# A change to a kernel

A Trainium2 kernel in raw Bass. Each change is traced through the code before it is run; then its result is given, and at the end why.

## The inputs

From the reference program:

~~~python
D_MODEL = 1024
BATCH = 1
SEQ = 512
DEPTH = 1
CONV_CH = D_MODEL
CONV_WIDTH = 31
N_HEADS = 16
HEAD_DIM = 64
ATTN_DIM = N_HEADS * HEAD_DIM
DILATION_GROUPS = ((128, 1), (512, 4), (2048, 16))
ATTN_BLOCK = 128
D_FF = 2816
FFN_CONV_WIDTH = 3
EPS = 1e-6
SPLITS = (2 * CONV_CH, 2 * CONV_CH + ATTN_DIM, 2 * CONV_CH + 2 * ATTN_DIM, 2 * CONV_CH + 3 * ATTN_DIM)
IN_COLS = 2 * CONV_CH + 3 * ATTN_DIM + 2 * D_MODEL
DEPTH_2 = 2
CHUNK = 64
Q_BLOCK = 128
N_MIXERS = 3
HEAD_DIM_2 = D_MODEL // N_HEADS
INNER = N_HEADS * HEAD_DIM_2
IDX_HEADS = 8
IDX_DIM = 64
TOPK_MAX = 256
DIFF_HEADS = N_HEADS // 2
DIFF_DIM = HEAD_DIM_2
ROPE_THETA = 10000.0
LN_EPS = 1e-5
RMS_EPS = 1e-5
ALPHA = (2.0 * DEPTH_2) ** 0.25
BETA = (8.0 * DEPTH_2) ** -0.25
A_IN = 4 * INNER + IDX_HEADS * IDX_DIM + IDX_HEADS + IDX_DIM
B_IN = 4 * INNER
C_IN = 4 * INNER
_drawn_inputs = setup_inputs
def setup_inputs(seed=0):
    out = dict(first_inputs(seed))
    for name, value in second_inputs(seed + 1).items():
        if name != "x":
            out[name + "_2"] = value
    return out
def setup_inputs(seed=0):
    import zlib
    import numpy as np
    out = dict(_drawn_inputs(seed))
    spreads = {}
    factors = {'gate_b': 8.0, 'conv_b': 3.847, 'q_norm_g': 3.914, 'k_norm_g': 3.407, 'ffn_conv_b': 3.867}
    for name, (base, spread) in spreads.items():
        noise = np.random.default_rng([zlib.crc32(name.encode()), seed]).standard_normal(out[name].shape)
        drawn = base * np.exp(spread * noise) if base else spread * noise
        out[name] = __import__('jax').numpy.asarray(drawn.astype(out[name].dtype))
    for name, factor in factors.items():
        out[name] = (out[name] * factor).astype(out[name].dtype)
    return out
~~~

## The kernel

This version passes the check below. Parts that the changes do not touch are left out, as marked.

~~~python
from contextlib import ExitStack
import concourse.bass as bass
import numpy as np
from concourse import mybir
F32 = mybir.dt.float32
F32R = mybir.dt.float32r
ALU = mybir.AluOpType
ACT = mybir.ActivationFunctionType
AX = mybir.AxisListType
P = 128
SEQ = 512
TT = SEQ // P
D = 1024
KT = D // P
HEADS = 16
HD = 64
PAIRS = HEADS // 2
CW = 31
# ... lines 19 to 29 left out
BIG = 1e30
MARK = -3e38
CREDIT = 8
SCORE_BANK, TURN_BANK, SLAB_BANK, OUT_BANK = ((0, 1), (2, 3)), (4, 5), 6, 7
CONV_STEPS = KT * CW
PHASES = [
    ("glu", 2 * KT), ("qkv", 20), ("early", 4), ("v_tail", 4), ("conv_out", 8), ("gates", 12), ("attn_out", 8), ("w_out", 8),
    ("up", 2 * FT), ("down", FT), ("idx", 5), ("q2", 8), ("kv2", 16), ("g2", 8), ("out_a", 8),
    ("qk_b", 2), ("v_b", 8), ("stick", 3 * PAIRS - 2), ("out_b", 8),
]
SLAB0, _n = {}, 0
for _name, _count in PHASES:
    SLAB0[_name] = _n
    _n += _count
SLABS = _n
SLAB_END = {name: SLAB0[name] + count for name, count in PHASES}
TILES = [
    ("glu", 16), ("qkv", 20), ("early", 4), ("v_tail", 4), ("conv_out", 8), ("gates", 12), ("attn_out", 8), ("w_out", 8),
    ("up", 2 * FT), ("down", 8), ("idx", 6), ("q2", 8), ("x_idx", 5), ("kv2", 16), ("g2", 8), ("out_a", 8),
    ("qk_b", 2), ("v_b", 8), ("stick", 3 * PAIRS - 2), ("out_b", 8),
]
TILE0, _n = {}, 8
for _name, _count in TILES:
    TILE0[_name] = _n
    _n += _count
PHASE_SLABS = dict(PHASES)
ACT_NEGATED = range(SLOTS, SLAB_END["early"])
X0, X_TURNS, X_FREE = {}, {}, {}
_hi = _turn = 0
for _name, _turned, _after in [("n1", 1, None), ("mix", 0, "gates"), ("n2", 1, "w_out"),
                               ("n3", 1, "up"), ("n4", 1, "g2")]:
    X0[_name], X_TURNS[_name] = _hi, _turn
    X_FREE[_name] = SLAB_END[_after] if _after else 0
    _hi += KT
    _turn += KT * _turned
A_EARLY, B_EARLY = 4, 2
A_FILL = 2 * [[2, 2, 0, 2], [2, 0, 2, 2], [0, 2, 2, 0]] + [[2, 2, 0, 2], [2, 0, 0, 0]] + [[4, 4]]
B_FILL = [[1, 1, 1, 1], [0, 1, 1, 1], [1, 0, 1, 1], [1, 1, 0, 1], [1, 1, 1, 0], [1, 1, 1, 1], [0, 0, 1, 0], [0, 1, 0, 0]] + [[2, 0]]
def quarters(fill, first):
    at, out = 4 * first, {}
    for i, row in enumerate(fill):
        for q, n in enumerate(row):
            out[i, q] = [((at + m) // 4, (at + m) % 4) for m in range(n)]
            at += n
    return out, at // 4
A_QUARTERS, A_SLABS = quarters(A_FILL, 0)
B_QUARTERS, B_SLABS = quarters(B_FILL, B_EARLY)
A_GATES = [(0, 0), (1, 4), (0, 1), (0, 2), (1, 5), (0, 3), (0, 4), (1, 6), (0, 5), (0, 6), (1, 7), (0, 7)]
assert A_SLABS == 16 - A_EARLY == len(A_GATES) and B_SLABS == 8
def slabs_done(table, i, q):
    return [n for n, part in table[i, q] if part == 3]
PROB_AT = [0, P, 3 * P, 6 * P]
PT_BLOCKS = 13
MB_AT = {1: 0, 2: 256, 3: 640}
MB_W = 1152
STICK_FILL = 6 * [[4, 4, 0, 4]] + [[4, 4, 0, 0], [4, 2, 0, 2]]
STICK_QUARTERS, STICK_SLABS = quarters(STICK_FILL, 0)
assert STICK_SLABS == 3 * PAIRS - 2
CONSTS = dict(ident=P, ones=P, dist=SEQ, nlnw=SEQ, slopes=HEADS, chunk=P, nbig=P,
              cos=TT * 32, sin=TT * 32)
SMALL = dict(ln_g=KT, ln_b=KT, g1=KT, gate_b=2 * KT, conv_b=KT, conv_g=KT, qg=1, kg=1, g2=KT, conv_w=KT * CW,
             fw=2 * FT * FCW, fb=2 * FT)
def columns(widths):
    at, out = 0, {}
    for name, w in widths.items():
        out[name] = slice(at, at + w)
        at += w
    return out, at
C_AT, C_W = columns(CONSTS)
S_AT, S_W = columns(SMALL)
def program(nc, x, wstream, consts, small, lnv, out):
    with ExitStack() as ctx:
        def fixed(name, shape, dt=F32):
            return ctx.enter_context(nc.sbuf_tensor(name, shape, dt))
        sems = {}
        def sem(name):
            if name not in sems:
                sems[name] = ctx.enter_context(nc.semaphore(name))
            return sems[name]
        PSUM = ctx.enter_context(nc.psum_tensor("PSUM", [P, 8, SEQ], F32))
        W_HI = fixed("W_HI", [P, SLOTS, SLAB], F32R)
        W_LO = fixed("W_LO", [P, SLOTS, SLAB], F32R)
        X_HI = fixed("X_HI", [P, KT, SEQ], F32R)
        X_LO = fixed("X_LO", [P, KT, SEQ], F32R)
        GATE_A = fixed("GATE_A", [P, KT, SEQ])
        GATE_B = fixed("GATE_B", [P, KT, SEQ])
        CONST = fixed("CONST", [P, C_W])
        SMALLS = fixed("SMALLS", [P, S_W])
        zero = fixed("zero", [P, 1])
        eps = fixed("eps", [P, 1])
        warm = fixed("warm", [P, 1])
        half_gate_b = fixed("half_gate_b", [P, 2 * KT])
        row_ms = fixed("row_sums", [P, 2 * TT])
        qscale = fixed("qscale", [P, 1])
        X_SCALED = GATE_B[:, :, :].rearrange("p k s -> p (k s)").rearrange("p (t d) -> p t d", t=TT)
        RESIDUAL = GATE_B[:, :, :].rearrange("p k s -> p (k s)").rearrange("p (t d) -> p t d", t=TT)
        X_TOKENS = GATE_A[:, :, :].rearrange("p k s -> p (k s)").rearrange("p (t d) -> p t d", t=TT)
        scope = ExitStack()
        def tmp(name, shape, dt=F32):
            return scope.enter_context(nc.sbuf_tensor(name, shape, dt))
        with nc.sbuf_tensor("O_HI", [P, TT, D], F32R) as O_HI:
            with nc.sbuf_tensor("O_LO", [P, TT, D], F32R) as O_LO:
                pass
        QKV = tmp("QKV", [P, 3, TT, D])
        with nc.sbuf_tensor("HEAD_BIAS", [P, 2, SEQ], F32) as HEAD_BIAS:
            pass
        with nc.sbuf_tensor("TRIANGLE", [P, 2, P], F32R) as TRIANGLE:
            with nc.sbuf_tensor("REST_EVEN", [P, 2, 3 * P], F32) as REST_EVEN:
                pass
        MASK = tmp("MASK", [P, MB_W])
        conv = scope.enter_context(ExitStack())
        with nc.sbuf_tensor("CONV_IN", [P, KT, SEQ + CW - 1], F32) as CONV_IN:
            pass
        CONV_LO = conv.enter_context(nc.sbuf_tensor("CONV_LO", [P, KT, SEQ], F32R))
        conv.enter_context(nc.sbuf_tensor("pad", [P, KT, CW - 1], F32))
        CONV = conv.enter_context(nc.sbuf_tensor("CONV", [P, KT, SEQ], F32))
        CONV_ROOT = conv.enter_context(nc.sbuf_tensor("CONV_ROOT", [P, 2, SEQ], F32))
        head_ms = conv.enter_context(nc.sbuf_tensor("head_ms", [P, 2 * TT, HEADS], F32))
        QK_SQ = conv.enter_context(nc.sbuf_tensor("QK_SQ", [P, 2, D], F32))
        CONV_HI = conv.enter_context(nc.sbuf_tensor("CONV_HI", [P, KT, SEQ], F32R))
        CONV_SQ = CONV_IN[:, :, 0:SEQ]
        conv.close()
        att = scope.enter_context(ExitStack())
        def attention_buffer(name, shape, dt=F32):
            return att.enter_context(nc.sbuf_tensor(name, shape, dt))
        QK_HI = attention_buffer("QK_HI", [P, 2, 2, SEQ], F32R)
        QK_LO = attention_buffer("QK_LO", [P, 2, 2, SEQ], F32R)
        V_HI = attention_buffer("V_HI", [P, TT, 2, P], F32R)
        V_LO = attention_buffer("V_LO", [P, TT, 2, P], F32R)
        PROBS = attention_buffer("PROBS", [P, 2, 10 * P])
        PT_HI = attention_buffer("PT_HI", [P, 2, PT_BLOCKS, P], F32R)
        PT_LO = attention_buffer("PT_LO", [P, 2, PT_BLOCKS, P], F32R)
        soft_stats = attention_buffer("soft_stats", [P, 3, TT, 2])
        INVERSE = attention_buffer("INVERSE", [P, SEQ])
        GATE_TANH = attention_buffer("GATE_TANH", [P, 1, SEQ])
        att.close()
        ix = scope.enter_context(ExitStack())
        def index_buffer(name, shape, dt=F32):
            return ix.enter_context(nc.sbuf_tensor(name, shape, dt))
        INDEX_Q = index_buffer("INDEX_Q", [P, TT, SEQ])
        INDEX_KW = index_buffer("INDEX_KW", [P, TT, IH + HD])
        INDEX_KW_T = index_buffer("INDEX_KW_T", [P, SEQ])
        INDEX_K = index_buffer("INDEX_K", [P, TT, P])
        INDEX_Q_T = index_buffer("INDEX_Q_T", [P, TT, SEQ])
        INDEX_K_T = index_buffer("INDEX_K_T", [P, SEQ])
        INDEX_RELU = index_buffer("INDEX_RELU", [P, 4, SEQ])
        ROPE_COS = index_buffer("ROPE_COS", [P, 2, D])
        ROPE_SIN = index_buffer("ROPE_SIN", [P, 2, D])
        INDEX_W = index_buffer("INDEX_W", [P, TT, IH])
        LARGEST = index_buffer("LARGEST", [P, 4, 8])
        ix.close()
        stick = scope.enter_context(ExitStack())
        def stick_buffer(name, shape, dt=F32):
            return stick.enter_context(nc.sbuf_tensor(name, shape, dt))
        STICK_QK_HI = stick_buffer("STICK_QK_HI", [P, 2, 2, SEQ], F32R)
        STICK_QK_LO = stick_buffer("STICK_QK_LO", [P, 2, 2, SEQ], F32R)
        STICK_V_HI = stick_buffer("STICK_V_HI", [P, TT, 2, P], F32R)
        STICK_V_LO = stick_buffer("STICK_V_LO", [P, TT, 2, P], F32R)
        TAKEN = stick_buffer("TAKEN", [P, 2, 10 * P])
        REST_ODD = stick_buffer("REST_ODD", [P, 2, SEQ])
        with nc.sbuf_tensor("NORM_GAINS", [P, 2, D], F32) as NORM_GAINS:
            pass
# ... lines 192 to 198 left out
        FFN_HI = ffn.enter_context(nc.sbuf_tensor("FFN_HI", [P, FT, SEQ], F32R))
        FFN_LO = ffn.enter_context(nc.sbuf_tensor("FFN_LO", [P, FT, SEQ], F32R))
# ... lines 201 to 218 left out
        def o_part(k):
            return slice(k * P, (k + 1) * P)
# ... lines 221 to 225 left out
        def cst(name):
            return CONST[:, C_AT[name]]
        def sml(name):
            return SMALLS[:, S_AT[name]]
        ident = cst("ident")
# ... lines 231 to 247 left out
        def _(sp):
# ... lines 249 to 254 left out
            for t in range(TT):
                parts = 2 if t == TT - 1 else 1
                for n in range(parts):
                    c = slice(n * D // parts, (n + 1) * D // parts)
# ... lines 259 to 282 left out
        def _(pe):
# ... lines 284 to 289 left out
            def transpose_x(name, src, ready):
                for t in range(TT):
                    pe.wait_ge(*ready(t))
                    for k in range(KT):
                        mm = pe.transpose(PSUM[:, k, t * P:(t + 1) * P], src[:, t, k * P:(k + 1) * P], ident)
                        if t == TT - 1:
                            mm.then_inc(sem("x_turned"), 1)
            def turn_scaled(scaled, free):
                for c in range(2):
                    if c:
                        pe.wait_ge(tile_free, free)
                    for t in range(TT):
                        if c == 0:
                            pe.wait_ge(sem("x_scaled"), scaled + t + 1)
                        for k in range(4 * c, 4 * c + 4):
                            mm = pe.transpose(PSUM[:, k, t * P:(t + 1) * P], X_TOKENS[:, t, k * P:(k + 1) * P], ident)
# ... lines 306 to 309 left out
            def f_phase(name, ready, hi=lambda k: X_HI[:, k, :], lo=lambda k: X_LO[:, k, :], upper=0, wide=False):
                s0, t0 = SLAB0[name], TILE0[name]
                def turn(i, first):
                    for j in range(4):
                        s = (s0 + 4 * i + j) % SLOTS
                        slab_ready(s0 + 4 * i + j)
                        bank = j + 4 * (i % 2) * wide
# ... lines 317 to 320 left out
                        for k in range(KT):
                            w = slice(k * P, (k + 1) * P)
                            if first and j == 0:
                                ready(k)
                            mm = mm3(PSUM[:, bank, :], W_HI[:, s, w], W_LO[:, s, w], hi(k), lo(k),
                                     k == 0, k == KT - 1)
                        mm.then_inc(slab_done, 1)
                turn(0, True)
                for i in range(1, PHASE_SLABS[name] // 4):
                    turn(i, False)
            def t_half(bank, s0, kts, hi, lo, free, ready=None, tokens=None, aside=None, slabs=None):
                pe.wait_ge(tile_free, free)
                def products(n, t):
                    s = (s0 + n) % SLOTS
                    for kk in range(2):
# ... lines 336 to 338 left out
                        a, w = slice(t * P, (t + 1) * P), slice(kk * SEQ, (kk + 1) * SEQ)
                        lh, ll = (hi[:, t, o_part(k)], lo[:, t, o_part(k)]) if hi is O_HI else (hi[:, k, a], lo[:, k, a])
                        mm = mm3(PSUM[:, bank + t, :], lh, ll, W_HI[:, s, w], W_LO[:, s, w], k == 0, k == kts - 1)
                    return mm
                def slab(n):
                    s = (s0 + n) % SLOTS
                    slab_ready(s0 + n)
                    for kk in range(2):
# ... lines 347 to 349 left out
                        for t in range(TT):
                            a, w = slice(t * P, (t + 1) * P), slice(kk * SEQ, (kk + 1) * SEQ)
                            lh, ll = (hi[:, t, o_part(k)], lo[:, t, o_part(k)]) if hi is O_HI else (hi[:, k, a], lo[:, k, a])
                            mm = mm3(PSUM[:, bank + t, :], lh, ll, W_HI[:, s, w], W_LO[:, s, w], k == 0, k == kts - 1)
# ... lines 354 to 378 left out
            def slab_quarter(n, part, s0, bank, free):
# ... lines 380 to 383 left out
                for k in range(2 * part, 2 * part + 2):
                    w = slice(k * P, (k + 1) * P)
                    mm = mm3(PSUM[:, bank, :], W_HI[:, s, w], W_LO[:, s, w], X_HI[:, k, :], X_LO[:, k, :],
# ... lines 387 to 389 left out
            def softmax_attention(a, name, table, early):
# ... lines 391 to 394 left out
                def turn_qk(i):
                    for j in range(2):
# ... lines 397 to 399 left out
                        for t in range(TT):
                            mm = pe.transpose(PSUM[:, TURN_BANK[j], t * P:(t + 1) * P], QKV[:, j, t, o_part(i)], ident)
                        mm.then_inc(sem(f"{a}_turned"), 1)
                def scores(i, q):
                    par, n, c = i % 2, (q + 1) * P, slice(q * P, (q + 1) * P)
# ... lines 405 to 407 left out
                    for part in range(3):
                        l, r = (QK_LO if part == 2 else QK_HI), (QK_LO if part == 1 else QK_HI)
                        for h in range(2):
                            d = slice(h * HD, (h + 1) * HD)
                            mm = pe.matmul(PSUM[:, SCORE_BANK[q % 2][h], 0:n], l[d, par, 0, c], r[d, par, 1, 0:n],
                                           start=part == 0, stop=part == 2)
                    mm.then_inc(sem(f"{a}_scores"), 1)
                def turn_p(i, q):
                    after(pe, f"{a}_exp", 8 * i + 2 * q + 2)
                    for h in range(2):
                        bank = TURN_BANK[q if q < 2 else h]
# ... lines 419 to 427 left out
                        at = h * (q + 1) * P if q < 2 else 0
                        for kb in range(q + 1):
                            k = PROB_AT[q] + kb * P
                            mm = pe.transpose(PSUM[:, bank, at + kb * P:at + (kb + 1) * P], PROBS[:, h, k:k + P], ident)
                        if q > 1 or h == 1:
                            mm.then_inc(sem(f"{a}_pturned"), 1)
                def turn_inverse(i):
# ... lines 435 to 438 left out
                    for q in range(TT):
                        mm = pe.transpose(PSUM[:, OUT_BANK, q * P:(q + 1) * P], INVERSE[:, o_part(q)], ident)
                    mm.then_inc(sem(f"{a}_iturned"), 1)
                def values(i):
# ... lines 443 to 445 left out
                    for h in range(2):
                        for kb in range(TT):
                            r = slice(4 * kb, 3 * kb + 4)
                            mm = mm3(PSUM[:, OUT_BANK, kb * P:], V_HI[:, kb, h, :], V_LO[:, kb, h, :],
                                     PT_HI[:, h, r, :].rearrange("p b q -> p (b q)"),
                                     PT_LO[:, h, r, :].rearrange("p b q -> p (b q)"),
                                     h == 0 and kb == 0, h == 1 and kb == TT - 1)
                    mm.then_inc(sem(f"{a}_pv"), 1)
                for n in range(early):
                    for part in range(4):
                        slab_quarter(n, part, s0, (SLAB_BANK, OUT_BANK)[n], t0)
                if a == "a":
                    pe.wait_ge(sem("q_normal"), 8)
                else:
                    pe.wait_ge(sem("rope_step"), 4 * 16)
                turn_qk(0)
                for i in range(PAIRS):
                    scores(i, 0)
                    if i:
                        turn_p(i - 1, 2)
                    fill(i, 0)
                    scores(i, 1)
                    if i:
                        turn_p(i - 1, 3)
                        turn_inverse(i - 1)
                    fill(i, 1)
                    scores(i, 2)
                    fill(i, 2)
                    if i < PAIRS - 1:
                        turn_qk(i + 1)
                    if i:
                        values(i - 1)
                    scores(i, 3)
                    turn_p(i, 0)
                    turn_p(i, 1)
                    fill(i, 3)
                turn_p(PAIRS - 1, 2)
                fill(PAIRS, 0)
                turn_p(PAIRS - 1, 3)
                turn_inverse(PAIRS - 1)
                fill(PAIRS, 1)
                values(PAIRS - 1)
            def stick_attention():
                s0, t0 = SLAB0["stick"], TILE0["stick"]
                def fill(i, q):
                    for n, part in STICK_QUARTERS[i, q]:
                        slab_quarter(n, part, s0, SLAB_BANK, t0 + n if n else t0 - 4)
                def scores(i, q):
                    par, n, c = i % 2, (q + 1) * P, slice(q * P, (q + 1) * P)
                    if q == 0:
                        after(pe, "c_qk_lo", 2 * i + 2)
                    after(pe, "c_taken", 4 * i + q - 1)
                    for part in range(3):
                        l, r = (STICK_QK_LO if part == 2 else STICK_QK_HI), (STICK_QK_LO if part == 1 else STICK_QK_HI)
                        for h in range(2):
# ... lines 501 to 509 stand in the diff
                    after(pe, "c_wt_lo", 4 * i + (0, 0, 2, 3)[q])
                    for h in range(2):
                        bank, at = (TURN_BANK[q], h * (q + 1) * P) if q < 2 else (TURN_BANK[h], 0)
                        for kb in range(q + 1):
                            k = PROB_AT[q] + kb * P
                            mm = pe.transpose(PSUM[:, bank, at + kb * P:at + (kb + 1) * P], TAKEN[:, h, k:k + P], ident)
                    mm.then_inc(sem("c_wturned"), 1)
                def values(i):
                    after(pe, "c_wt_lo", 4 * i + 4)
                    after(pe, "c_v_lo", i + 1)
                    after(pe, "c_o", i)
                    for h in range(2):
                        for kb in range(TT):
                            r = slice(4 * kb, 3 * kb + 4)
                            mm = mm3(PSUM[:, OUT_BANK, kb * P:], STICK_V_HI[:, kb, h, :], STICK_V_LO[:, kb, h, :],
                                     WT_HI[:, h, r, :].rearrange("p b q -> p (b q)"),
                                     WT_LO[:, h, r, :].rearrange("p b q -> p (b q)"),
                                     h == 0 and kb == 0, h == 1 and kb == TT - 1)
                    mm.then_inc(sem("c_pv"), 1)
                fill(0, 0)
                pe.wait_ge(tile_free, t0)
                for i in range(PAIRS):
                    scores(i, 0)
                    if i:
                        turn_w(i - 1, 2)
                        fill(i, 0)
                    scores(i, 1)
                    if i:
                        turn_w(i - 1, 3)
                    fill(i, 1)
                    scores(i, 2)
                    fill(i, 2)
                    if i:
                        values(i - 1)
                    turn_w(i, 0)
                    turn_w(i, 1)
                    scores(i, 3)
                    fill(i, 3)
                turn_w(PAIRS - 1, 2)
                s0, t0 = SLAB0["out_b"], TILE0["out_b"]
                def ready(k):
                    pe.wait_ge(sem("c_ol"), k + 1)
                pe.wait_ge(sem("c_taken"), 4 * PAIRS)
                t_half(0, s0, KT, O_HI, O_LO, t0 - 1, ready, slabs=(0,))
                turn_w(PAIRS - 1, 3)
                t_half(0, s0, KT, O_HI, O_LO, t0 - 1, ready, slabs=(1,))
                values(PAIRS - 1)
                t_half(0, s0, KT, O_HI, O_LO, t0 - 1, ready, slabs=(2, 3))
                t_half(4, s0 + KT // 2, KT, O_HI, O_LO, t0, tokens="out_b_token")
            pe.wait_ge(const_in, 32)
            transpose_x("n1", X_SCALED, lambda t: (sem("x_scaled"), t + 1))
# ... lines 561 to 568 left out
            pe.matmul(PSUM[:, 0, :], cst("ones"), CONV_SQ[:, 0, :], start=True, stop=True).then_inc(sem("conv_ms"), 1)
# ... lines 570 to 579 left out
            def turn_residual(ks, bank, ready):
                pe.wait_ge(tile_free, ready)
                for t in range(TT):
                    for k in ks:
                        mm = pe.transpose(PSUM[:, bank + k - ks[0], t * P:(t + 1) * P], RESIDUAL[:, t, k * P:(k + 1) * P], ident)
# ... lines 585 to 591 left out
            s, n = (s0 + 4) % SLOTS, IH + HD
            slab_ready(s0 + 4)
            for k in range(KT):
                w = slice(k * n, (k + 1) * n)
# ... lines 596 to 601 left out
            for t in range(TT):
                mm = pe.transpose(PSUM[:, 1, t * n:(t + 1) * n], INDEX_KW_T[0:n, t * P:(t + 1) * P],
                                  CONST[0:n, C_AT["ident"].start:C_AT["ident"].start + n])
# ... lines 605 to 608 left out
            for k in range(TT + 1):
                for t in range(TT):
                    src = INDEX_Q[:, t, k * P:(k + 1) * P] if k < TT else INDEX_K[:, t, :]
                    mm = pe.transpose(PSUM[:, k, t * P:(t + 1) * P], src, ident)
# ... lines 613 to 615 left out
            for u in range(3 * IH):
                qb, h = u // IH + 1, u % IH
                r = slice(h % 2 * HD, h % 2 * HD + HD)
# ... lines 619 to 627 left out
            for j in range(2):
                s = (SLAB0["qk_b"] + j) % SLOTS
                slab_ready(SLAB0["qk_b"] + j)
                for k in range(KT):
                    w = slice(k * P, (k + 1) * P)
# ... lines 633 to 640 left out
            pe.wait_ge(sem("c_tables"), 2)
            stick_attention()
        @block.scalar
        def _(act):
# ... lines 645 to 660 left out
            def copy_tokens(name, j0, turns=None, first_bank=0):
                s0 = SLAB0[name]
                turns = turns or PHASE_SLABS[name] // 8
                for i in range(0, turns):
                    for c in range(2):
                        act.wait_ge(slab_done, s0 + 8 * i + 4 * c + 4)
                        for t in range(TT):
                            dst = QKV[:, bass.ds(i + j0, 1), t, c * SEQ:(c + 1) * SEQ]
                            bank = (first_bank + 4 * c) % 8 + t
                            act.activation(dst, PSUM[:, bank:bank + 1, :], ACT.Copy).then_inc(tile_free, 1)
            def attention(a, sq, sk, name, table, early):
# ... lines 672 to 678 left out
                def v_hi(i):
                    after(act, f"{a}_pv", i)
                    for h in range(2):
                        d = slice(h * HD, (h + 1) * HD)
                        act.activation(V_HI[:, :, h, d], QKV[:, 2, :, i * P + h * HD:i * P + (h + 1) * HD], ACT.Copy)\
# ... lines 684 to 689 left out
                def pt_hi(i, q, h=None):
# ... lines 691 to 693 left out
                    if h is None:
                        dst, src = pt_block(PT_HI, slice(0, 2), q), \
# ... lines 696 to 699 left out
                def spread(i):
                    after(act, f"{a}_inv", i + 1)
                    after(act, f"{a}_o", i)
                    act.activation(INVERSE[:, :].rearrange("p (n d) -> p n d", d=HD),
                                   dup(soft_stats[:, 2, :, :].rearrange("p q h -> p (q h)"), HD), ACT.Copy)\
# ... lines 705 to 712 left out
                def gate(n):
                    act.wait_ge(slab_done, s0 + n + 1)
                    if a == "a":
                        half, tile = A_GATES[n]
                        if half:
# ... lines 718 to 723 left out
                    else:
                        after(act, "b_gated", n)
                        bank = OUT_BANK if early and n == 1 else SLAB_BANK
                        act.activation(GATE_TANH[:, 0, :], PSUM[:, bank, :], ACT.Tanh, scale=0.5).then_inc(sem("b_gate"), 1)
# ... lines 728 to 730 left out
                for buf in (V_HI, V_LO):
                    for h in range(2):
                        d = slice((1 - h) * HD, (2 - h) * HD)
                        act.activation(buf[:, :, h, d], zero[:, 0:1].unsqueeze(2).to_broadcast([P, TT, HD]), ACT.Copy)\
# ... lines 735 to 884 left out
            act.activation(INDEX_KW_T[0:IH + HD, :], PSUM[0:IH + HD, 0, :], ACT.Copy).then_inc(tile_free, 1)
            act.wait_ge(sem("i_kw"), 1)
            act.activation(INDEX_KW[:, :, :], PSUM[:, 1, 0:TT * (IH + HD)].rearrange("p (t n) -> p t n", t=TT),
# ... lines 888 to 894 left out
            for u in range(3 * IH):
# ... lines 896 to 898 left out
                act.activation(INDEX_RELU[:, u % 4, 0:n], PSUM[:, u % 4, 0:n], ACT.Relu, scale=HD ** -0.5)\
# ... lines 900 to 902 left out
            attention("b", -(HD ** -0.5), 1.0, "g2", B_QUARTERS, B_EARLY)
# ... lines 904 to 911 left out
            def stick_qk_hi(i, j, slab, bank):
                act.wait_ge(slab_done, slab + 1)
                after(act, "c_scores", 4 * i - 4)
                act.activation(STICK_QK_HI[:, i % 2, j, :], PSUM[:, bank, :], ACT.Copy, scale=(HD ** -0.5, 1.0)[j])\
# ... lines 916 to 918 left out
            for buf in (STICK_V_HI, STICK_V_LO):
                for h in range(2):
                    d = slice((1 - h) * HD, (2 - h) * HD)
                    act.activation(buf[:, :, h, d], zero[:, 0:1].unsqueeze(2).to_broadcast([P, TT, HD]), ACT.Copy)\
# ... lines 923 to 926 left out
            def taken(i, q):
                u, n, at = 4 * i + q, (q + 1) * P, PROB_AT[q]
                z = PSUM[:, SCORE_BANK[q % 2][0]:SCORE_BANK[q % 2][1] + 1, 0:n]
# ... lines 930 to 933 left out
                act.activation(TAKEN[:, :, at:at + n], z, ACT.Sigmoid).then_inc(sem("c_taken"), 1)
# ... lines 935 to 938 left out
            def stick_v_hi(i):
                after(act, "c_pv", i)
                for h in range(2):
                    d = slice(h * HD, (h + 1) * HD)
                    act.activation(STICK_V_HI[:, :, h, d], QKV[:, 2, :, i * P + h * HD:i * P + (h + 1) * HD], ACT.Copy)\
# ... lines 944 to 980 left out
        def _(dve):
# ... lines 982 to 1003 left out
            def add_residual(name, c, t, first_bank=0):
                token_done(name, c, t)
                r = RESIDUAL[:, t, c * SEQ:(c + 1) * SEQ]
                bank = (first_bank + 4 * c) % 8 + t
                dve.tensor_tensor(r, PSUM[:, bank, :], r, ALU.add).then_inc(tile_free, 1)
            def attention(a, sq, sk, bias, name, table, early):
                t0 = TILE0[name]
                def head_bias(i):
                    after(dve, "a_biased", 8 * i)
                    for h in range(2):
                        dve.scalar_tensor_tensor(HEAD_BIAS[:, h, :], cst("dist"), cst("slopes")[:, 2 * i + h:2 * i + h + 1],
                                                 cst("nlnw"), ALU.mult, ALU.add).then_inc(sem("a_hb"), 1)
# ... lines 1016 to 1021 left out
                def v_lo(i):
                    if i == 0:
                        after(dve, f"{a}_v_zero", 4)
                    for h in range(2):
                        d = slice(h * HD, (h + 1) * HD)
                        after(dve, f"{a}_v_hi", 2 * i + h + 1)
                        ins = dve.tensor_tensor(V_LO[:, :, h, d], QKV[:, 2, :, i * P + h * HD:i * P + (h + 1) * HD],
# ... lines 1029 to 1034 left out
                def biased(i, q):
# ... lines 1036 to 1038 left out
                    for h in range(2):
                        if a == "a" and q == 0:
                            after(dve, "a_hb", 2 * i + h + 1)
                        dve.tensor_tensor_reduce(PROBS[:, h, PROB_AT[q]:PROB_AT[q] + n], PSUM[:, SCORE_BANK[q % 2][h], 0:n],
                                                 bias(q, h), 1.0, 3e38, ALU.add, ALU.min,
                                                 soft_stats[:, 0, q, h:h + 1]).then_inc(sem(f"{a}_biased"), 1)
                def pt_lo(i, q, h=None):
                    after(dve, f"{a}_pt_hi", pt_count(i, q, 1 if h is None else h))
                    n = (q + 1) * P
                    both = slice(0, 2) if h is None else h
# ... lines 1049 to 1054 left out
                def gate(n):
                    if a == "a":
                        half, tile = A_GATES[n]
                        if half:
# ... lines 1059 to 1062 left out
                    else:
                        after(dve, "b_gate", n + 1)
                        bank = OUT_BANK if early and n == 1 else SLAB_BANK
                        dve.scalar_tensor_tensor(GATE_A[:, n, :], GATE_TANH[:, 0, :], 1.0, PSUM[:, bank, :], ALU.add, ALU.mult)\
# ... lines 1067 to 1138 left out
            def rope(src, heads, cos, sin, n):
                a = ROPE_COS[:, n % 2, 0:heads * HD].rearrange("p (h e) -> p h e", e=32)
                b = ROPE_SIN[:, n % 2, 0:heads * HD].rearrange("p (h e) -> p h e", e=32)
# ... lines 1142 to 1144 left out
                def half(x, j):
# ... lines 1146 to 1152 left out
                dve.tensor_tensor(half(v, 0), half(a, 0), half(b, 1), ALU.subtract).then_inc(step, 1)
                return dve.tensor_tensor(half(v, 1), half(a, 1), half(b, 0), ALU.add)
# ... lines 1155 to 1174 left out
            def deviation_bias(nth, t, parts=1):
                dve.wait_ge(sem("gained"), TT * (nth - 1) + t + 1)
                for n in range(parts):
                    c = slice(n * D // parts, (n + 1) * D // parts)
# ... lines 1179 to 1216 left out
            def head_squares(j, tiles=range(TT)):
                dve.wait_ge(tile_free, TILE0["qkv"] + 8 * j + 8)
                for t in tiles:
# ... lines 1220 to 1225 left out
                    dve.tensor_reduce(head_ms[:, n, :], QK_SQ[:, n % 2, :].rearrange("p (h e) -> p h e", e=HD),
# ... lines 1227 to 1243 left out
            dve.tensor_scalar(head_ms[:, :, :], head_ms[:, :, :], 1.0 / HD, EPS, ALU.mult, ALU.add)\
                .then_inc(sem("q_ms"), 1)
            dve.tensor_scalar(st_q, sml("qg"), -(HD ** -0.5), None, ALU.mult).then_inc(sem("q_inv"), 1)
# ... lines 1247 to 1249 left out
            for j in range(2):
                for t in range(TT):
                    v = QKV[:, j, t, :].rearrange("p (h e) -> p h e", e=HD)
                    dve.tensor_tensor(v, v, dup(head_ms[:, j * TT + t, :], HD), ALU.mult).then_inc(sem("q_normal"), 1)
# ... lines 1254 to 1313 left out
            def trig(name, t):
                return cst(name).rearrange("p (t e) -> p t e", e=32)[:, t, :]
# ... lines 1316 to 1324 left out
            dve.tensor_copy(INDEX_K[:, :, 0:HD], INDEX_KW[:, :, IH:]).then_inc(sem("ki_half"), 1)
            dve.tensor_copy(INDEX_K[:, :, HD:P], INDEX_KW[:, :, IH:]).then_inc(sem("ki_half"), 1)
# ... lines 1327 to 1331 left out
            for qb in range(1, 4):
                a = MB_AT[qb] + qb * P
                dve.tensor_scalar(MASK[:, a:a + P], cst("chunk"), -1.0, None, ALU.mult).then_inc(sem("i_w"), 1)
# ... lines 1335 to 1342 left out
                                         ALU.add).then_inc(sem("i_acc"), 1)
            need(dve, "i_acc", 3 * IH)
            top = sem("top")
            for n in range(TOPK // 8):
                for qb in range(1, 4):
                    acc = MASK[:, MB_AT[qb]:MB_AT[qb] + (qb + 1) * P]
                    if n:
                        dve.wait_ge(top, 6 * n - 3 + qb)
                    dve.max(LARGEST[:, qb, :], acc).then_inc(top, 1)
                for qb in range(1, 4):
                    acc = MASK[:, MB_AT[qb]:MB_AT[qb] + (qb + 1) * P]
                    dve.wait_ge(top, 6 * n + qb)
                    dve.match_replace(out=acc, in_to_replace=LARGEST[:, qb, :], in_values=acc, imm_value=MARK)\
                        .then_inc(top, 1)
            dve.wait_ge(top, 6 * (TOPK // 8))
            dve.tensor_scalar(MASK[:, :], MASK[:, :], MARK, BIG, ALU.not_equal, ALU.mult).then_inc(sem("masked"), 1)
            dve.wait_ge(tile_free, TILE0["kv2"] + 8)
            for j in range(2):
                for t in range(TT):
                    rope(QKV[:, j, t, :], HEADS, trig("cos", t), trig("sin", t), 8 + 4 * j + t)\
                        .then_inc(sem("rope_step"), 1)
            dve.wait_ge(sem("rope_step"), 4 * 16)
            dve.wait_ge(sem("masked"), 1)
            def chosen(q, h):
                return MASK[:, MB_AT[q]:MB_AT[q] + (q + 1) * P] if q else cst("chunk")
            attention("b", -(HD ** -0.5), 1.0, chosen, "g2", B_QUARTERS, B_EARLY)
            def scaled(t):
                inverse_deviation(1, t)
                dve.tensor_scalar(X_TOKENS[:, t, :], RESIDUAL[:, t, :], mean_var[:, t, 0:1], mean_var[:, t, 1:2],
                                  ALU.subtract, ALU.mult).then_inc(sem("x_scaled"), 1)
            for t in range(TT):
                layer_part("out_a", 1, 0, t)
            for t in range(TT):
                layer_part("out_a", 1, 1, t)
                layer_variance(1, t)
                if t:
                    scaled(t - 1)
            scaled(TT - 1)
            for k in range(KT):
                dve.wait_ge(sem("x_gained"), k + 1)
                lo_sbuf(O_T[:, k, :], "n4", k)
            for t in range(TT):
                centred_gain(1, t)
            for t in range(TT):
                deviation_bias(1, t)
            def stick_qk_lo(i, j, bank):
                after(dve, "c_qk_hi", 2 * i + j + 1)
                dve.scalar_tensor_tensor(STICK_QK_LO[:, i % 2, j, :], PSUM[:, bank, :], (HD ** -0.5, 1.0)[j],
                                         STICK_QK_HI[:, i % 2, j, :].bitcast(F32), ALU.mult, ALU.subtract)\
                    .then_inc(sem("c_qk_lo"), 1)
                after(dve, "c_qk_lo", 2 * i + j + 1)
                dve.sem_inc(tile_free, 1)
            for j in range(2):
                stick_qk_lo(0, j, j)
            dve.tensor_copy(TRIANGLE[:, 0, :], ident).then_inc(sem("c_tables"), 1)
            dve.tensor_copy(TRIANGLE[:, 1, :], cst("nbig")).then_inc(sem("c_tables"), 1)
            def weights(i, q):
                u, n, at = 4 * i + q, (q + 1) * P, PROB_AT[q]
                r = rest(q)
                after(dve, "c_left", u + 1)
                for h in range(2):
                    dve.tensor_tensor_scan(r[:, h, n - 1::-1], r[:, h, n - 1::-1], zero[:, 0:1].to_broadcast([P, n]), 1.0,
                                           ALU.mult, ALU.add).then_inc(sem("c_rest"), 1)
                after(dve, "c_rest", 2 * u + 2)
                after(dve, "c_taken", u + 1)
                w = TAKEN[:, :, at:at + n - 1]
                dve.tensor_tensor(w, w, r[:, :, 1:n], ALU.mult).then_inc(sem("c_weights"), 1)
            def wt_lo(i, q):
                after(dve, "c_wt_hi", 4 * i + q + 1)
                dve.tensor_tensor(wt_block(WT_LO, q), wt_turned(q), wt_block(WT_HI, q).bitcast(F32), ALU.subtract)\
                    .then_inc(sem("c_wt_lo"), 1)
            def stick_v_lo(i):
                if i == 0:
                    after(dve, "c_v_zero", 4)
                for h in range(2):
                    d = slice(h * HD, (h + 1) * HD)
                    after(dve, "c_v_hi", 2 * i + h + 1)
                    ins = dve.tensor_tensor(STICK_V_LO[:, :, h, d], QKV[:, 2, :, i * P + h * HD:i * P + (h + 1) * HD],
                                            STICK_V_HI[:, :, h, d].bitcast(F32), ALU.subtract)
                ins.then_inc(sem("c_v_lo"), 1)
            def slabs(i, q):
                for n in slabs_done(STICK_QUARTERS, i, q):
                    pair, kind = (n // 3, n % 3) if n < 3 * PAIRS - 3 else (PAIRS - 1, 2)
                    if kind < 2:
                        stick_qk_lo(pair + 1, kind, SLAB_BANK)
                    else:
                        after(dve, "c_gate", pair + 1)
                        g = GATE_A[:, pair, :]
                        dve.tensor_tensor(g, PSUM[:, SLAB_BANK, :], g, ALU.mult).then_inc(sem("c_gated"), 1)
                        after(dve, "c_gated", pair + 1)
                        dve.sem_inc(tile_free, 1)
            def stick_output(i):
                after(dve, "c_pv", i + 1)
                after(dve, "c_gated", i + 1)
                dve.tensor_tensor(QKV[:, 1, :, o_part(i)], PSUM[:, OUT_BANK, :].rearrange("p (t q) -> p t q", q=P),
                                  GATE_A[:, i, :].rearrange("p (t q) -> p t q", q=P), ALU.mult).then_inc(sem("c_o"), 1)
            def stick_out_lo(i):
                after(dve, "c_oh", i + 1)
                dve.tensor_tensor(O_LO[:, :, o_part(i)], QKV[:, 1, :, o_part(i)], O_HI[:, :, o_part(i)].bitcast(F32),
                                  ALU.subtract).then_inc(sem("c_ol"), 1)
            slabs(0, 0)
            for i in range(PAIRS):
                weights(i, 0)
                if i:
                    wt_lo(i - 1, 2)
                    slabs(i, 0)
                weights(i, 1)
                if i:
                    stick_v_lo(i - 1)
                    wt_lo(i - 1, 3)
                slabs(i, 1)
                weights(i, 2)
                slabs(i, 2)
                if i:
                    stick_output(i - 1)
                wt_lo(i, 0)
                wt_lo(i, 1)
                weights(i, 3)
                if i:
                    stick_out_lo(i - 1)
                slabs(i, 3)
            stick_v_lo(PAIRS - 1)
            wt_lo(PAIRS - 1, 2)
            wt_lo(PAIRS - 1, 3)
            stick_output(PAIRS - 1)
            stick_out_lo(PAIRS - 1)
            for t in range(TT):
                layer_part("out_b", 2, 0, t)
            for t in range(TT):
                layer_part("out_b", 2, 1, t)
                layer_variance(2, t)
                centred_gain(2, t)
                inverse_deviation(2, t)
                deviation_bias(2, t, 2 if t == TT - 1 else 1)
def constants():
    p, s = np.arange(P)[:, None], np.arange(SEQ)[None, :]
    dist = (3 * P + p - s).astype(np.float64)
    count = (dist >= 0) * ((dist <= 128) * 1.0 + (dist % 4 == 0) + (dist % 16 == 0))
    valid = count > 0
    c = {
        "ident": np.eye(P), "ones": np.ones((P, P)),
        "dist": np.where(valid, dist, 0.0),
        "nlnw": np.where(valid, -np.log(np.maximum(count, 1)), BIG),
        "slopes": np.broadcast_to(2.0 ** (-8.0 * np.arange(1, HEADS + 1) / HEADS), (P, HEADS)),
        "chunk": np.where((p // CHUNK) < (s[:, :P] // CHUNK), BIG, 0.0),
        "nbig": np.where(p < s[:, :P], 0.0, -BIG),
    }
    inv = (1.0 / (np.float32(10000.0) ** (np.arange(0, HD, 2, dtype=np.float32) / np.float32(HD)))).astype(np.float32)
    ang = np.arange(SEQ, dtype=np.float32)[:, None] * inv[None, :]
    for name, f in (("cos", np.cos), ("sin", np.sin)):
        c[name] = f(ang).astype(np.float32).reshape(TT, P, 32).transpose(1, 0, 2).reshape(P, TT * 32)
    return np.concatenate([np.asarray(c[n], np.float32) for n in CONSTS], axis=1)
def f_slabs(w):
    return w.reshape(KT, P, -1, P).transpose(2, 1, 0, 3).reshape(-1, P, SLAB)
def t_slabs(w, n=SEQ):
    kts = w.shape[0] // P
    return w.reshape(kts // 2, 2, P, -1, n).transpose(3, 0, 2, 1, 4).reshape(-1, P, 2 * n)
def alternate(a, b):
    return np.stack([a, b], axis=1).reshape(-1, *a.shape[1:])
def weight_stream(i):
    w_in, wa, wb, up = i["w_in"][0], i["w_in_a_2"][0], i["w_in_b_2"][0], i["w_up"][0]
    f = f_slabs
    rest = wa[:, 4608:4680].reshape(KT, P, 72).transpose(1, 0, 2).reshape(1, P, KT * 72)
    q, k, g = f(wb[:, 0:D]), f(wb[:, D:2 * D]), f(wb[:, 3 * D:4 * D])
    stick = np.stack([q[1:], k[1:], g[:-1]], axis=1).reshape(-1, P, SLAB)
    qkv, gates = t_slabs(w_in[:, 2 * D:5 * D]), (f(w_in[:, 5 * D:6 * D]), f(w_in[:, 6 * D:7 * D]))
    parts = [
        alternate(f(w_in[:, D:2 * D]), f(w_in[:, 0:D])),
        qkv[:20], gates[1][:A_EARLY], qkv[20:], f(i["w_conv_out"][0]),
        np.stack([gates[half][tile] for half, tile in A_GATES]), f(i["w_attn_out"][0]), t_slabs(i["w_out"][0]),
        alternate(f(up[:, FF:]), f(up[:, :FF])), t_slabs(i["w_down"][0]),
        t_slabs(wa[:, 4096:4608]), np.pad(rest, ((0, 0), (0, 0), (0, SLAB - KT * 72))),
        t_slabs(wa[:, 0:D]), t_slabs(wa[:, D:3 * D]), f(wa[:, 3 * D:4 * D]), t_slabs(i["w_out_a_2"][0]),
        q[:1], k[:1], t_slabs(wb[:, 2 * D:3 * D]), stick, g[-1:],
        t_slabs(i["w_out_b_2"][0]),
    ]
    assert sum(len(x) for x in parts) == SLABS
    return np.concatenate(parts)
def small_inputs(i):
    def cols(v):
        return v.reshape(-1, P).T
    def taps(w):
        return w.reshape(w.shape[0], -1, P).transpose(2, 1, 0).reshape(P, -1)
    def pairs(a):
        return np.stack([a[..., FF:].reshape(-1, FT, P), a[..., :FF].reshape(-1, FT, P)], axis=2)\
            .reshape(-1, 2 * FT * P)
    s = dict(ln_g=cols(i["ln_g_2"][0]), ln_b=cols(i["ln_b_2"][0]), g1=cols(i["norm1_g"][0]), gate_b=cols(i["gate_b"][0]), conv_b=cols(i["conv_b"][0]),
             conv_g=cols(i["conv_norm_g"][0]), qg=np.tile(i["q_norm_g"][0], 2)[:, None],
             kg=np.tile(i["k_norm_g"][0], 2)[:, None], g2=cols(i["norm2_g"][0]), conv_w=taps(i["conv_w"][0]),
             fw=taps(pairs(i["ffn_conv_w"][0])), fb=cols(pairs(i["ffn_conv_b"][0])[0]))
    return np.concatenate([s[n] for n in SMALL], axis=1)
def kernel(**inputs):
    import concourse.bacc as bacc
    from concourse.bass_utils import run_bass_kernel_spmd
    i = {k: np.asarray(v) for k, v in inputs.items()}
    arrays = arrays_of(i)
    nc = bacc.Bacc("TRN2", target_bir_lowering=False, num_devices=1, dynamic_dma_scratch_size=1024)
    args = [nc.dram_tensor(n, a.shape, F32, kind="ExternalInput").ap() for n, a in arrays.items()]
    args.append(nc.dram_tensor("out", (SEQ, D), F32, kind="ExternalOutput").ap())
    program(nc, *args)
    r = run_bass_kernel_spmd(nc, [arrays], core_ids=[0])
    return r.results[0]["out"].reshape(1, SEQ, D)
def arrays_of(i):
    return dict(x=np.ascontiguousarray(i["x"][0]), wstream=np.ascontiguousarray(weight_stream(i)),
                consts=np.ascontiguousarray(constants()), small=np.ascontiguousarray(small_inputs(i)),
                lnv=np.ascontiguousarray(np.stack([i["ln_g_2"], i["ln_b_2"]])))
~~~

## The check

Each version is built for the chip and then run in the instruction-level simulator with its race detector on. The run must end, and the outputs must be finite and agree with the reference within bounds. A version can fail by a data race, a semaphore race, a deadlock, NaN or inf, wrong values, a read of memory that it has not written, or a refusal by the build. The simulator fills memory that was never written with NaN and refuses most reads of bytes that still belong to an earlier tile. The race detector takes semaphore waits and drains, with what follows from them, as order. Queue order serves between TensorE's matmuls and transposes, except in the row-tile case below; on another engine it does not order a compute instruction's write after an earlier compute instruction's read, whatever the distance. It also counts as data races, when nothing orders them, two engines on one PSUM bank and 32-partition quadrant, reads included; two matmuls from different row tiles of one tiling mode into one bank and quadrant; and two Pool instructions in which different Q7 cores both read or both write the same 16 partitions, the cores being counted from each operand's start partition. A wait on an engine's compute instruction covers its earlier compute instructions. Most reads of SBUF or PSUM bytes last written under another tensor's name are refused, padding included.

## Change 1, to the kernel above

~~~diff
--- before.py
+++ after.py
@@ -501,9 +501,11 @@
                             d = slice(h * HD, (h + 1) * HD)
                             pe.matmul(PSUM[:, SCORE_BANK[q % 2][h], 0:n], l[d, par, 0, c], r[d, par, 1, 0:n],
                                       start=part == 0, stop=False, skip_group_check=True)
-                    for h in range(2):
-                        mm = pe.matmul(PSUM[:, SCORE_BANK[q % 2][h], q * P:n], TRIANGLE[:, 1, :], TRIANGLE[:, 0, :],
-                                       start=False, stop=True, skip_group_check=True)
+                    for turn in range(2):
+                        for half in range(2):
+                            d, bank = slice(half * HD, (half + 1) * HD), SCORE_BANK[q % 2][half ^ turn]
+                            mm = pe.matmul(PSUM[:, bank, q * P + half * HD:q * P + (half + 1) * HD], TRIANGLE[d, 1, :],
+                                           TRIANGLE[d, 0, d], start=False, stop=turn == 1, skip_group_check=True)
                     mm.then_inc(sem("c_scores"), 1)
                 def turn_w(i, q):
                     after(pe, "c_weights", 4 * i + q + 1)
~~~

### Trace

1. The single hunk is in `scores(i, q)` of `stick_attention`, on TensorE. It replaces two K=128 mask matmuls (one per head, columns `q * P:n`) with four matmuls over `turn` and `half`. Each takes `TRIANGLE[d, 1, :]` as stationary and `TRIANGLE[d, 0, d]` as moving, and writes 64 columns of `SCORE_BANK[q % 2][half ^ turn]`. `stop` becomes `turn == 1`, and `c_scores` rides on the last `mm`. No buffer or semaphore is added.

2. Shapes. `HD = 64`, so `d` is partitions 0:64 for `half = 0` and 64:128 for `half = 1`. The stationary operand is [64, 128], the moving one [64, 64], and the output [128, 64] fp32. Both inputs are float32r in SBUF and start at the same partition, 0 or 64. The Trainium skill, "TensorE: Matmul & The Clock Gate", says the row tile position follows the operands' start partition, at 0, 32, 64 or 96. These are therefore legal row tiles (0, 0) and (64, 0), with M = 128. The score matmuls `l[d, par, 0, c]`, `r[d, par, 1, 0:n]` have the same form, so all are in one tiling mode.

3. Values. `TRIANGLE[:, 0, :]` is `ident` and `TRIANGLE[:, 1, :]` is `nbig`. The old product gives out[m, j] = nbig[j, m]. The new product with slice `d` gives out[m, j'] = nbig[64·half + j', m], because `TRIANGLE[d, 0, d]` is a 64×64 identity. It lands at column `q*P + 64·half + j'`, so the added value is unchanged.

4. Coverage. For q = 0 the banks are (0, 1).
- (turn 0, half 0): bank 0, columns 0:64, row tile 0.
- (0, 1): bank 1, columns 64:128, row tile 64.
- (1, 0): bank 1, columns 0:64, row tile 0.
- (1, 1): bank 0, columns 64:128, row tile 64.

For q = 1 the banks are 2, 3, 3, 2 over columns 128:256. For the last trip, i = 7 and q = 3, they are 2, 3, 3, 2 over columns 384:448, 448:512, 384:448, 448:512, ending exactly at 512. Each bank receives both halves once.

5. Written-bits. The `start=part == 0` matmul clears the bank and sets bits on columns `0:n` for all four quadrants. The mask matmuls use `start=False` on columns inside `0:n`, so they accumulate. Each bank gets `stop=True` once, in turn 1, on its last write.

6. First read of `TRIANGLE`. VectorE writes it with two `tensor_copy` instructions, each `.then_inc(sem("c_tables"), 1)`. TensorE runs `pe.wait_ge(sem("c_tables"), 2)` before `stick_attention()`. The new slices are subsets of those bytes under the same name, so that wait closes the question.

7. Counts. `mm.then_inc(sem("c_scores"), 1)` still fires once per call, 32 times in all. `after(act, "c_scores", 4 * i - 4)` therefore sees the same values. A wait on the last matmul covers the earlier ones. The removed block held no wait. ScalarE's waits before the Sigmoid in `taken` are in lines left out.

8. Do two row tiles meet in one bank and quadrant? Before the change, bank h received K=64 writes only from row tile 64·h, and the mask matmul used the full array. The TensorE stream for i = 0, q = 0 now runs: part 2, h = 0 (tile 0, bank 0); part 2, h = 1 (tile 64, bank 1); then (0, 0) tile 0 into bank 0; (0, 1) tile 64 into bank 1; (1, 0) tile 0 into bank 1; (1, 1) tile 64 into bank 0. Turn 0 keeps each tile on its own bank. Turn 1 crosses them.

9. Follow the crossing. Matmul (0, 1) from row tile 64 and matmul (1, 0) from row tile 0 are adjacent in the queue. Both write bank 1 on all 128 partitions, which is all four quadrants. No `wait_ge`, `after` or drain stands between them, and the only increment comes after (1, 1). The columns are disjoint (64:128 against 0:64), but the check counts by bank and quadrant, and it does not accept queue order across row tiles of one tiling mode. The Trainium skill, "PSUM — Partial Sum Buffer", says different row tiles cannot access one bank at the same time, that software must synchronize them, and that such a pair raises a collision error. Matmul (1, 1) from tile 64 into bank 0 conflicts in the same way with (0, 0) and with the score matmuls of h = 0.

10. Weighing. Operands are legal, values and written-bits are right, the `TRIANGLE` read is ordered, and the semaphore counts are unchanged. The one fault is the unordered pair of row tiles on bank 1, met at the first `scores(0, 0)` and present on every schedule, since both instructions sit in one queue with no wait. The forecast is a data race of the PSUM bank conflict kind, reported at matmul (turn 1, half 0).

Verdict before the run: it fails with a data race (chance of passing: 4 in 100).

### Result

The version failed with a data race.

~~~text
PsumBankConflict: PSUM bank conflict (core 0): PE WRITE(PSUM) and the earlier PE WRITE(PSUM) both use PSUM bank 1, partitions 0-31, and nothing orders them: the earlier instruction is PE instruction #6313 and engine PE is only synchronized with PE instructions through #6281. PSUM collision: two Tensor Engine matmuls from different row tiles (stationary operands at SBUF partitions 64 and 0, tiling mode 64x128) write the same PSUM bank quadrant (partitions 0-127 and 0-127) without ordering. The PE array runs different row tiles of one tiling mode concurrently; on trn2 this is NRT error 1004 (PSUM_COLLISION) at 4 or more fp32 columns per matmul and silently wrong sums at 1-2 columns.
Prior Instruction I-8536 :  PE Matmult out=[dt.float32@PSUM_set+576:[[4096, 128], [1, 64]]] in=[dt.float32r@TRIANGLE_set+16448:[[256, 64], [1, 64]], dt.float32r@TRIANGLE_set+16512:[[256, 64], [1, 128]]] start_tensor_calc=False stop_tensor_calc=False tile_size=(64, 128) tile_position=(64, 0) 
Current Instruction I-8537 :  PE Matmult out=[dt.float32@PSUM_set+512:[[4096, 128], [1, 64]]] in=[dt.float32r@TRIANGLE_set:[[256, 64], [1, 64]], dt.float32r@TRIANGLE_set+128:[[256, 64], [1, 128]]] start_tensor_calc=False stop_tensor_calc=True tile_size=(64, 128) tile_position=(0, 0) 
~~~

## Trying a fix

Step 9 found it: I-8536 (PSUM+576, position (64, 0)) is turn 0, half 1; I-8537 (PSUM+512, position (0, 0)) is turn 1, half 0. Each bank needs both halves, and the repair supplies a completion wait between turns.

~~~diff
--- before.py
+++ after.py
@@ -503,4 +503,7 @@
                                       start=part == 0, stop=False, skip_group_check=True)
                     for turn in range(2):
+                        if turn:
+                            mm.then_inc(sem("c_mask_turn"), 1)
+                            pe.wait_ge(sem("c_mask_turn"), 4 * i + q + 1)
                         for half in range(2):
                             d, bank = slice(half * HD, (half + 1) * HD), SCORE_BANK[q % 2][half ^ turn]
~~~

The last turn 0 matmul raises c_mask_turn, and its wait covers the earlier score and mask matmuls, so both crossed writes follow them. Calls run in order of 4 * i + q, so the count matches. The wait names an earlier instruction of the same queue and cannot deadlock. Reuse of a bank pair two calls later rests on c_taken and, likely, ScalarE's left-out c_scores wait. The remaining risk is one more semaphore, likely within the limit. Chance of passing: 90 in 100.

The patched version passed the check.

The run confirms that the wait on `c_mask_turn` orders both crossed writes and that its count suits all calls; the patched version was not run on a chip. It cures the fault: turn 1 starts only after turn 0 has completed. It gives up any overlap between the turns, while the four half-height matmuls stay. The try marked ScalarE's left-out wait and the semaphore limit as likely; the pass fits both.

## Why change 1 failed

The rule that decides comes from the check and the Trainium skill, "PSUM — Partial Sum Buffer", which agree: row tiles of one tiling mode can run concurrently, and software must order their use of one bank and quadrant, even on disjoint columns. The page reports error 1004 from 4 fp32 columns upward, and these matmuls write 64, so a chip is expected to raise it too (not run). Before the change, the full-array mask matmul brought no second row tile of that mode into a bank.

The trace in hindsight. Steps 8 and 9 decided it, by listing the TensorE stream in issue order. Step 10 is too narrow where it calls the pair on bank 1 the one fault: step 9 had named the same fault on bank 0, and calls with odd `q` meet it on banks 2 and 3. The message confirms the tiling mode and tile positions behind step 2, and that the build accepted the operands. Step 7 left ScalarE's waits in `taken` to left-out lines without guessing. The second conflict of step 9, on bank 0, was not reported, since the message stops at bank 1; the patched version does not have it, because the same wait covers it.

To carry over. When a full-array matmul is split into row tiles, list the row tile and PSUM bank of each matmul in issue order. A bank and quadrant written from two row tiles of one tiling mode needs a semaphore wait or a drain between the writes, even when the columns are disjoint.
